# A change to a kernel

A Trainium2 kernel in raw Bass for eight cores. Each change is traced through the code before it is run; then its result is given, and at the end why.

## The inputs

From the reference program:

~~~python
D_MODEL = 1024
BATCH = 2
SEQ = 8192
DEPTH = 1
MIX_WIDTH = D_MODEL
ATTN_WIDTH = MIX_WIDTH // 2
SSM_WIDTH = MIX_WIDTH - ATTN_WIDTH
HEAD_DIM = 64
N_Q_HEADS = ATTN_WIDTH // HEAD_DIM
N_KV_HEADS = 2
KV_GROUP = N_Q_HEADS // N_KV_HEADS
WINDOW = 128
BLOCK = 128
ROPE_THETA = 500000.0
ROT_DIM = HEAD_DIM // 4
SSM_GROUP_CH = 16
N_SSM_GROUPS = SSM_WIDTH // SSM_GROUP_CH
SSM_STATE = 64
DT_MIN = 0.001
DT_MAX = 0.1
D_FF = 128 * ((8 * D_MODEL // 3 + 127) // 128)
CONV_WIDTH = 3
NORM_EPS = 1e-5
Q_COLS = N_Q_HEADS * HEAD_DIM
KV_COLS = N_KV_HEADS * HEAD_DIM
IN_COLS = Q_COLS + 2 * KV_COLS + SSM_WIDTH
MASK_VALUE = -1e30
def setup_inputs(seed: int = 0) -> dict:
    key = jax.random.key(seed)
    ks = jax.random.split(key, 28)
    f32 = jnp.float32
    nrm = lambda k, shape, s: jax.random.normal(k, shape, f32) * s
    gain = lambda k, shape: 1.0 + 0.01 * jax.random.normal(k, shape, f32)
    L_, G, P, C = DEPTH, N_SSM_GROUPS, SSM_STATE, SSM_GROUP_CH
    x = jax.random.normal(ks[0], (BATCH, SEQ, D_MODEL), f32)
    lam_im = math.pi * jnp.broadcast_to(jnp.arange(P, dtype=f32), (L_, G, P)) + 0.01 * jax.random.normal(ks[6], (L_, G, P), f32)
    log_step = jax.random.uniform(ks[7], (L_, G), f32, math.log(DT_MIN), math.log(DT_MAX))
    return {
        "x": x,
        "ln1_g": gain(ks[1], (L_, D_MODEL)),
        "w_in": nrm(ks[2], (L_, D_MODEL, IN_COLS), D_MODEL ** -0.5),
        "b_in": nrm(ks[3], (L_, IN_COLS), 0.02),
        "sinks": nrm(ks[4], (L_, N_Q_HEADS), 1.0),
        "lam_re": -0.5 + 0.01 * jax.random.normal(ks[5], (L_, G, P), f32),
        "lam_im": lam_im,
        "log_step": log_step,
        "ssm_b_re": nrm(ks[8], (L_, G, P, C), (2 * C) ** -0.5),
        "ssm_b_im": nrm(ks[9], (L_, G, P, C), (2 * C) ** -0.5),
        "ssm_c_re": nrm(ks[10], (L_, G, C, P), (2 * P) ** -0.5),
        "ssm_c_im": nrm(ks[11], (L_, G, C, P), (2 * P) ** -0.5),
        "ssm_d": nrm(ks[12], (L_, G, C), 1.0),
        "w_glu": nrm(ks[13], (L_, SSM_WIDTH, SSM_WIDTH), SSM_WIDTH ** -0.5),
        "b_glu": nrm(ks[14], (L_, SSM_WIDTH), 0.02),
        "g_attn": gain(ks[15], (L_, ATTN_WIDTH)),
        "g_ssm": gain(ks[16], (L_, SSM_WIDTH)),
        "w_out": nrm(ks[17], (L_, MIX_WIDTH, D_MODEL), MIX_WIDTH ** -0.5),
        "ln2_g": gain(ks[18], (L_, D_MODEL)),
        "w_up": nrm(ks[19], (L_, D_MODEL, 2 * D_FF), D_MODEL ** -0.5),
        "conv_w": nrm(ks[20], (L_, CONV_WIDTH, 2 * D_FF), CONV_WIDTH ** -0.5),
        "conv_b": nrm(ks[21], (L_, 2 * D_FF), 0.02),
        "w_down": nrm(ks[22], (L_, D_FF, D_MODEL), D_FF ** -0.5),
        "lnf_g": gain(ks[23], (D_MODEL,)),
    }
~~~

## The kernel

This version passes the check below. Parts that the changes do not touch are left out, as marked.

~~~python
import math
from contextlib import ExitStack
import numpy as np
import ml_dtypes
import concourse.bass as bass
import concourse.mybir as mybir
from concourse.bass_utils import run_bass_kernel_spmd
F32 = mybir.dt.float32
I32 = mybir.dt.int32
BF = mybir.dt.bfloat16
AF = mybir.ActivationFunctionType
ALU = mybir.AluOpType
AX = mybir.AxisListType
D = 1024
SEQ = 8192
QT = 2048
NH = 8
G = 32
DFF = 2816
NFC = DFF // 128
EPS = 1e-5
PI = math.pi
TWO_PI = 2.0 * math.pi
NTOK = QT + 128
NPT = 2560
class Counts:
    def __init__(self, known):
        self.n = {}
        self.value = {}
        self.known = known
    def up(self, name, event, by=1):
        self.n[name] = self.n.get(name, 0) + by
        self.value[name, event] = self.n[name]
        return by
    def of(self, name, event):
        return 1 if self.known is None else self.known.value[name, event]
    def last(self, name):
        return 1 if self.known is None else self.known.n[name]
SEMS = """consts memo w_in0 w_in1 w_in2 w_in3 w_in4 w_in5 w_vec w_pool x_in0 x_in1 x_in2 sq ln rstd hn hn_tp hnT u_acc u_out
z_tp z_act z_vec z_edge acc rope_in0 rope_in1 rope_a rope_b rope_add v_out v_tiles
ssm_in prep_v prep_a lb_b lb_a lb_x lb_tp lb pw_keep
score mx neg expo esk esk_exp den rden pT pt0 pt1 pv att att_sq att_ln att_rstd att_hn att_tp att_mix
# ... lines 43 to 48 left out
PH_A = ("w_vec w_pool sq ln rstd hn hn_tp hnT u_acc u_out z_tp z_act z_vec z_edge acc rope_a rope_b rope_add v_out v_tiles "
        "prep_v prep_a lb_b lb_a lb_x lb_tp lb pw_keep score mx neg expo esk esk_exp den rden pT pt0 pt1 pv att att_sq "
        "att_ln att_rstd att_hn att_tp att_mix").split()
PH_P = "cl_b cl_a cl ly2 kt kt_out t_zero t_put".split()
PH_C = ("arg ang sin absv cos decay coef bu_pre pre swap state st_copy bu rot_v rot_sum scan rot y_acc y_out gelu "
        "g_out y_in y_in0 y_in1 y_in2 y_in3 y_bf y_bf1 w_glu w_out").split()
PH_D = ("glu gate gated gsq gss gms gcol gstd grs mix_s proj res res_sq res_std "
        "res_rstd res_hn res_tp hn2T hs_out0 hs_out1 hs_out2 hs_out3").split()
PH_E = "wu up evac tap silu act_out wd".split()
NT = 64
NJ = 257
NA = 40
WIN = (4, 5, 6, 7, 3, 2, 1, 0)
def build_program(known):
    nc = bass.Bass("TRN2", target_bir_lowering=False)
    cnt = Counts(known)
    def din(name, shape, dt=F32):
        return nc.dram_tensor(name, list(shape), dt, kind="ExternalInput").ap()
# ... lines 67 to 100 left out
    out_d = nc.dram_tensor("out", [QT, D], F32, kind="ExternalOutput").ap()
    hs_d = nc.dram_tensor("hs", [QT, D], F32, kind="Internal").ap()
    gs_d = nc.dram_tensor("gs", [128, G, NJ], F32, kind="Internal").ap()
    es = ExitStack()
    psum = es.enter_context(nc.psum_tensor("psum", [128, 8, 512], F32))
# ... lines 106 to 108 left out
    sem = {s: es.enter_context(nc.semaphore(s)) for s in SEMS}
    def at(name, event):
        return sem[name], cnt.of(name, event)
    def end(name):
        return sem[name], cnt.last(name)
    def up(name, event, by=1):
        return sem[name], cnt.up(name, event, by)
    base = (nc.sbuf_base + 31) // 32 * 32
    top = [0]
    def f32(name, n):
        t = nc.alloc_sbuf_tensor_at(name, [128, n], F32, offset=base + 4 * top[0])
        top[0] += (n + 7) // 8 * 8
        return t[:]
    def bf(name, n):
        t = nc.alloc_sbuf_tensor_at(name, [128, n], BF, offset=base + 4 * top[0])
        top[0] += (n // 2 + 7) // 8 * 8
        return t[:]
# ... lines 126 to 144 left out
    CONSTS = [(ident_b, identb_d), (g1, g1_d), (flags, flags_d), (bub, bub_d), (ball, ball_d), (swapj, swapj_d), (maskt, mask_d), (sinkb, sink_d), (sgn, sgn_d), (dsk, dsk_d),
              (jcol, jcol_d), (bglu, bglu_d), (gmix, gmix_d), (cw, cw_d), (cb, cb_d)]
    R_Z = top[0]
# ... lines 148 to 152 left out
    R_Q = top[0]
    qTt = bf("qT", 4 * 17 * 128).rearrange("p (c t) -> p c t", c=4)
    R_K = top[0]
    kTt = bf("kT", 18 * 128)
    Vt = bf("V", 18 * 128).rearrange("p (j n) -> p j n", j=18)
    R_A = top[0]
# ... lines 159 to 164 left out
    R_T = top[0]
# ... lines 166 to 172 left out
    R_END = top[0]
# ... lines 174 to 177 left out
    def block(c, k):
        top[0] = R_Z + (c * 3 + k) * 1024
# ... lines 180 to 195 left out
    SSM_IN = [(pr["lre"], lre_d), (pr["lim"], lim_d), (pr["dt"], lstep_d)] + [
        (t.rearrange("p g c -> p (g c)"), d) for t, d in [(bs1, bs1_d), (bs2, bs2_d)]]
    top[0] = R_T
    LB = [bf(f"LB{i}", G * 128).rearrange("p (g n) -> p g n", g=G) for i in range(3)]
    btb = bf("btb", 512).rearrange("p (g c) -> p g c", g=G)
    R_W = top[0]
# ... lines 202 to 217 left out
    TT = bf("TT", G * 128).rearrange("p (g n) -> p g n", g=G)
# ... lines 219 to 223 left out
    CL = bf("CL", G * 144).rearrange("p (g n) -> p g n", g=G)
# ... lines 225 to 233 left out
    AB = f32("AB", 16)
# ... lines 235 to 244 left out
    R_H = top[0]
# ... lines 246 to 273 left out
    def by_token(t):
        return t.rearrange("p (t j) -> p j t", t=8)
# ... lines 276 to 298 left out
    UP = [(0, 410), (410, 410), (820, 410), (1230, 410), (1640, 408)]
    GC = [(0, 52), (52, 52), (104, 51), (155, 51), (206, 51)]
    def own_tile(n):
        return (0, 8) if n == 0 else (8 + 128 * (n - 1), 128)
    def bc16(t):
        return t.unsqueeze(2).to_broadcast([128, G, 16])
    WCH = [(ch, i % 6) for i, ch in enumerate((6, 7, 8, 9, 4, 14, 0, 10, 1, 11, 2, 12, 3, 13, 5))]
    def jobs(w):
        if w == 5:
            return [("r", 0, 4), ("v", 0, 5), ("r", 0, 0), ("r", 0, 1), ("t", 0, 0), ("r", 0, 2), ("r", 0, 3)]
        if w > 5:
            return [("r", 0, cj) for cj in range(5)] + [("v", 0, 5)] + [("r", 1, cj) for cj in range(4)] + [("v", 1, 5), ("r", 1, 4), ("t", 0, 0)]
        return []
    def rope_table(w, h):
        return (0, 256) if w == 5 else (256 + (w - 6) * 1024 + h * 512, 512)
    def rope_cols(w, h, cj):
        if cj == 5:
            lo, nb, nt = (4 * h, 128, 4) if w > 5 else (0, 32, 8)
            return lambda hn, dc: hn[:, dc, lo:lo + nt, 128 - nb:128], nb * nt, by_place(vT[:, 0:8 * nb])[:, lo:lo + nt, :], nt, nb
        if w == 5 and cj == 4:
            return lambda hn, dc: hn[:, dc, :, 96:128], 256, by_place(kTt[:, 0:256]), 8, 32
        if w == 5:
            return lambda hn, dc: hn[:, dc, :, 112:128], 128, by_place(qTt[:, cj, 0:128]), 8, 16
        n0 = (w - 6) * 8
        dst = qTt[:, cj, (1 + n0) * 128:(9 + n0) * 128] if cj < 4 else kTt[:, (2 + n0) * 128:(10 + n0) * 128]
        return lambda hn, dc: hn[:, dc, 4 * h:4 * h + 4, :], 512, by_place(dst)[:, 4 * h:4 * h + 4, :], 4, 128
    def by_place(t):
        return t.rearrange("p (b t) -> p t b", t=8)
    def v_tiles(w):
        return slice(0, 2) if w == 5 else slice(2 + (w - 6) * 8, 10 + (w - 6) * 8)
    def z_place(k):
        w, c = WIN[k // 4], k % 4
        if w < 6:
            return Zp[:, c, w // 2, :, w % 2 * 128:w % 2 * 128 + 128]
        return Zo[:, 8 * c:8 * c + 8, 1 + (w - 6) * 128:129 + (w - 6) * 128]
# ... lines 334 to 373 left out
    PLAN = list(order())
    assert PLAN.count(("early", 22)) == 1 and NT - NA >= 22
    def u_bank(t):
        return 6 + t % 2 if t < NA else 6
    acc_user = []
    tp_user = []
    for step, n in PLAN:
# ... lines 381 to 390 left out
        if step == "job":
            w, kind, h, cj = n
            acc_user += [("rope_a", (w, h, cj)), ("rope_b", (w, h, cj))] if kind == "r" else [("v_out" if kind == "v" else "v_tiles", (w, h))]
    acc_at = {u: k for k, u in enumerate(acc_user)}
    tp_at = {u: k for k, u in enumerate(tp_user)}
    rope_order = [k for s, k in acc_user if s == "rope_a"]
    last_acc = len(acc_user) - 1
    def h_buf(s):
        return s % 2 if s < 5 else 0
    def win_part(ch):
        c = ch - 6 if 6 <= ch < 10 else ch if ch < 6 else ch - 4
        return (winu if 6 <= ch < 10 else winq)[:, :, c * 128:(c + 1) * 128]
    def v4(t):
        return t.rearrange("p (g t c) -> p g t c", g=8, t=8)
    def lb_factors(n, second):
        gs = slice(n % 4 * 8, n % 4 * 8 + 8)
        return (pw[n // 4][second][:, gs, 7::-1].unsqueeze(3).to_broadcast([128, 8, 8, 16]),
                (bt, bt2)[second][:, gs, :].unsqueeze(2).to_broadcast([128, 8, 8, 16]))
    def cl_factors(c, second):
        gs = slice(c * 8, c * 8 + 8)
        return (pwk[second][:, gs, :].unsqueeze(3).to_broadcast([128, 8, 9, 16]),
                (cs1, cs2)[second][:, gs, :].unsqueeze(2).to_broadcast([128, 8, 9, 16]))
    def yq(g, n):
        return zq[:, g // 8, g % 8 * NJ:(g % 8 + n) * NJ].rearrange("p (g j) -> p g j", g=n)
    def angles(e, k):
        x, ki = C1[k % 2], S1[k % 2]
        e.wait_ge(*at("arg", (k, 7)))
        if k >= 2:
            e.wait_ge(*at("rot", (4 * k - 5, 1)))
        e.tensor_scalar(ki.bitcast(I32), x, 1.0 / TWO_PI, None, ALU.mult).then_inc(*up("ang", (k, 1)))
        e.wait_ge(*at("ang", (k, 1)))
        e.scalar_tensor_tensor(x, ki.bitcast(I32), -TWO_PI, x, ALU.mult, ALU.add).then_inc(*up("ang", (k, 2)))
        e.wait_ge(*at("ang", (k, 2)))
        e.tensor_scalar(x, x, PI, -PI, ALU.min, ALU.max).then_inc(*up("ang", (k, 3)))
    def pe(e):
        e.wait_ge(*end("consts"))
        def tp_bank(event):
            k = tp_at[event]
            if k >= 2:
                e.wait_ge(*at(*tp_user[k - 2]))
            return psb[4 + k % 2]
        def turn(t):
            e.wait_ge(*at("hn", t))
            o = tp_bank(("hnT", t))
            for c in range(8):
                ins = e.transpose(o[:, c * 128:(c + 1) * 128], hnb[t % 3][:, c * 128:(c + 1) * 128], ident_b)
            ins.then_inc(*up("hn_tp", t))
        def project_u(t):
            if t == 0:
                for ch in (6, 8):
                    e.wait_ge(*at("w_vec", ch))
                    e.wait_ge(*at("w_pool", ch + 1))
            e.wait_ge(*at("hnT", t))
            if t >= 2:
                e.wait_ge(*at("u_out", t - 2 if t <= NA else t - 1))
            h = hnT[h_buf(t // 8)]
            for dc in range(8):
                ins = e.matmul(ps[u_bank(t)], h[:, dc, t % 8, :], winu[:, dc, :], start=(dc == 0), stop=(dc == 7))
            ins.then_inc(*up("u_acc", t))
        def turn_u(k):
            s, c = divmod(k, 4)
            e.wait_ge(*at("u_out", 8 * s + 7))
            o = tp_bank(("z_act" if k % 2 == 0 else "z_vec", k))
            for j in range(8):
                ins = e.transpose(o[:, j * 128:(j + 1) * 128], ub[s % 2][:, c * 8 + j].rearrange("p t c -> p (t c)"), ident_b)
            ins.then_inc(*up("z_tp", k))
        def acc_bank(b):
            if b >= 4:
                e.wait_ge(*at(*acc_user[b - 4]))
            return ps[b % 4]
        def project(w, kind, h, n):
# ... lines 462 to 472 left out
            cols, num = rope_cols(w, h, n)[0:2]
            for s, ch in (("rope_a", n), ("rope_b", 6 + n)) if kind == "r" else (("v_out", 5),):
                b = acc_at[s, (w, h, n) if kind == "r" else (w, h)]
                o = acc_bank(b)
# ... lines 477 to 479 left out
        def scores(n):
            for k in range(4):
                if n == 0:
                    e.wait_ge(*at(*acc_user[last_acc - (last_acc - k) % 4]))
                else:
                    e.wait_ge(*at("expo", (n - 1, 2 * k + 1)))
                e.matmul(ps[k], ident_b, maskt[:, 0:512] if n == 1 else maskt[:, 512:1024], start=True, stop=False)
                for h in (2 * k, 2 * k + 1):
                    b0 = 64 * (h // 4)
                    ins = e.matmul(ps[k][:, (h % 2) * 256:(h % 2) * 256 + 256], qTt[b0:b0 + 64, h % 4, n * 128:(n + 1) * 128],
                                   kTt[b0:b0 + 64, n * 128:(n + 2) * 128], start=False, stop=(h % 2 == 1))
                ins.then_inc(*up("score", (n, k)))
        def turn_p(n):
            for half in range(2):
                e.wait_ge(*at("expo", (n, half * 4 + 3)))
                o = tp_bank(("pt0", n) if half == 0 else ("pt1", n))
                for i in range(8):
                    ins = e.transpose(o[:, i * 128:(i + 1) * 128], pbf[n % 2][:, half * 4 + i // 2, (i % 2) * 128:(i % 2 + 1) * 128], ident_b)
                ins.then_inc(*up("pT", (n, half)))
        def values(n):
            e.wait_ge(*at("pt0", n))
            e.wait_ge(*at("pt1", n))
            e.wait_ge(*at("att_sq", n - 1) if n > 0 else at("u_out", NA - 1))
            for h in range(8):
                for kk in range(2):
                    ins = e.matmul(ps[7][:, h * 64:(h + 1) * 64], ptb[:, h * 2 + kk, :],
                                   Vt[:, n + kk, (h // 4) * 64:(h // 4 + 1) * 64], start=(kk == 0), stop=(kk == 1))
            ins.then_inc(*up("pv", n))
        def turn_att(n):
            e.wait_ge(*at("att_hn", n))
            o = tp_bank(("att_mix", n))
            for c in range(4):
                ins = e.transpose(o[:, c * 128:(c + 1) * 128], attb[:, c * 128:(c + 1) * 128], ident_b)
            ins.then_inc(*up("att_tp", n))
# ... lines 514 to 538 left out
        def toeplitz(g4):
            e.wait_ge(*at("cl", g4 // 2))
            if g4 >= 4:
                e.wait_ge(*at("kt_out", g4 - 4))
            for j in range(4):
                g = g4 * 4 + j
                ins = e.matmul(ps[4 + g4 % 4][0:16, j * 128:(j + 1) * 128], btb[:, g, :], CL[:, g, 0:128], start=True, stop=True)
            ins.then_inc(*up("kt", g4))
        def inputs(q):
            if q >= 2 and q % 4 >= 2:
                e.wait_ge(*at("rot_v", (q - 2, 1)))
            for j in range(2):
                ins = e.matmul(ps[q % 2][:, j * 256:(j + 1) * 256], LB[0][:, 2 * q + j, :], Zo[:, 2 * q + j, 0:256], start=True, stop=True)
            ins.then_inc(*up("bu", (q, 0)))
            for j in range(2):
                for r in (0, 64):
                    ins = e.matmul(ps[2 + q % 2][r:r + 64, j * 256:(j + 1) * 256], LB[0][:, 2 * q + j, 64 - r:128 - r], Zo[:, 2 * q + j, 0:256], start=True, stop=True)
            ins.then_inc(*up("bu", (q, 1)))
# ... lines 557 to 569 left out
        def earlier_inputs(k):
            for b in range(4):
                if k > 0:
                    e.wait_ge(*at("rot_v", (4 * k - 2 + b % 2, b // 2)))
                for j in range(2):
                    g = 8 * k + 2 * b + j
                    for s in range(3):
                        num = 255 if s == 2 else 256
                        ins = e.matmul(ps[b][:, j * 256:j * 256 + num], LB[2 - s][:, g, :], Zp[:, k, s, 2 * b + j, 0:num],
                                       start=(s == 0), stop=(s == 2))
                ins.then_inc(*up("bu_pre", (k, b)))
# ... lines 581 to 596 left out
        def glu(k):
            c, m = divmod(k, 4)
            j0, nb = GC[c]
            if k >= 3:
                e.wait_ge(*at("gate", k - 3))
            for kc in range(4):
                ins = e.matmul(ps[(0, 1, 3)[k % 3]][:, 0:8 * nb], wglub[:, kc, m * 128:(m + 1) * 128],
                               ybq[kc][:, 8 * j0:8 * (j0 + nb)], start=(kc == 0), stop=(kc == 3))
            ins.then_inc(*up("glu", k))
        def square_sum(k):
            c, m = divmod(k, 4)
            e.wait_ge(*at("gsq", k))
            if m == 0 and c > 0:
                e.wait_ge(*at("gms", c - 1))
            e.matmul(ps[2][0:1, 0:8 * GC[c][1]], ones, sq2[k % 2][:, 0:8 * GC[c][1]], start=(m == 0), stop=(m == 3)).then_inc(*up("gss", k))
# ... lines 612 to 617 left out
        def oproj(n):
            t0, r = own_tile(n)
            for hf in range(2):
                if n > 0:
                    e.wait_ge(*at("res", (n - 1, hf)))
                for f in range(8):
                    m = qTt[:, f, t0 + 120:t0 + 120 + r] if f < 4 else mixS[:, f - 4, t0:t0 + r]
                    if n == 0 and f == 4 and hf == 0:
                        e.wait_ge(*end("mix_s"))
                    ins = e.matmul(ps[4 + 2 * hf + f // 4][0:r, :], m, woutb[:, f, hf * 512:(hf + 1) * 512], start=(f % 4 == 0), stop=(f % 4 == 3))
                ins.then_inc(*up("proj", (n, hf)))
        def turn_rows(n):
            r = own_tile(n)[1]
            e.wait_ge(*at("res_hn", n))
            if n >= 1:
                e.wait_ge(*at("hn2T", n - 1))
            for c in range(8):
                ins = e.transpose(psb[3][:, c * r:(c + 1) * r], hb2[n % 2][0:r, c * 128:(c + 1) * 128], ident_b[0:r, 0:r])
            ins.then_inc(*up("res_tp", n))
# ... lines 637 to 670 left out
        def square(t):
            s = t % 3
            e.wait_ge(*at(f"x_in{s}", t))
            if t >= 3:
                e.wait_ge(*at("hn_tp", t - 3))
            e.activation(hnb[s], xt[s], AF.Square, scale=1.0 / 32, accum_out=sst[s][:, 0:1]).then_inc(*up("sq", t))
            e.wait_ge(*at("sq", t))
            e.activation(sst[s][:, 1:2], sst[s][:, 0:1], AF.Ln, bias=epst).then_inc(*up("ln", t))
            e.wait_ge(*at("ln", t))
            e.activation(sst[s][:, 1:2], sst[s][:, 1:2], AF.Exp, scale=-0.5).then_inc(*up("rstd", t))
        def turned(t):
            s = t // 8
            k = tp_at["hnT", t]
            e.wait_ge(*at("hn_tp", t))
            if s >= 2:
                e.wait_ge(*at("u_acc", t - 8 if s >= 5 else t - 16))
                if t % 8 == 0 and s < 5 and jobs(WIN[s - 2]):
                    e.wait_ge(*at("acc", max(b for b, u in enumerate(acc_user) if u[1][0] == WIN[s - 2])))
            e.activation(hnT[h_buf(s)][:, :, t % 8, :], psb[4 + k % 2].rearrange("p (c t) -> p c t", c=8), AF.Copy).then_inc(*up("hnT", t))
        def expo(n, half):
            e.wait_ge(*at("neg", n))
            if n >= 2:
                e.wait_ge(*at("pT", (n - 2, half)))
            for h in range(4 * half, 4 * half + 4):
                e.activation(pbf[n % 2][:, h, :], ps[h // 2][:, h % 2 * 256:h % 2 * 256 + 256], AF.Exp, bias=negm[:, h:h + 1], scale=0.125,
                             accum_out=rsum[n % 2][:, h:h + 1]).then_inc(*up("expo", (n, h)))
# ... lines 697 to 762 left out
        def gate_weights(i):
            e.wait_ge(*at(f"wg_in{i % 3}", i))
            if i < 2:
                e.activation(wglub[:, 2 * i:2 * i + 2, :], wstD[i % 3].rearrange("p (c n) -> p c n", c=2), AF.Copy).then_inc(*up("w_glu", i))
            else:
                e.activation(woutb[:, i - 2, :], wstD[i % 3], AF.Copy, scale=gmix[:, i - 2:i - 1]).then_inc(*up("w_out", i))
# ... lines 769 to 789 left out
        def gate(k):
            c, m = divmod(k, 4)
            if k >= 3:
                e.wait_ge(*at("gsq", k - 3))
                e.wait_ge(*at("mix_s", k - 3))
            e.wait_ge(*at("glu", k))
            n = 8 * GC[c][1]
            e.activation(gs[k % 3][:, 0:n], ps[(0, 1, 3)[k % 3]][:, 0:n], AF.Sigmoid, bias=bglu[:, m:m + 1]).then_inc(*up("gate", k))
        def gate_square(k):
            n = 8 * GC[k // 4][1]
            e.wait_ge(*at("gated", k))
            if k >= 2:
                e.wait_ge(*at("gss", k - 2))
            e.activation(sq2[k % 2][:, 0:n], gs[k % 3][:, 0:n], AF.Square, scale=512.0 ** -0.5).then_inc(*up("gsq", k))
# ... lines 804 to 811 left out
        def root2(n):
            r = own_tile(n)[1]
            e.wait_ge(*at("res", (n, 1)))
            if n >= 2:
                e.wait_ge(*at("res_tp", n - 2))
            e.activation(hb2[n % 2][0:r], xr[n % 4][0:r], AF.Square, scale=1.0 / 32, accum_out=st2[n % 2][0:r, 0:1]).then_inc(*up("res_sq", n))
            e.wait_ge(*at("res_sq", n))
            e.activation(st2[n % 2][0:r, 1:2], st2[n % 2][0:r, 0:1], AF.Sqrt, bias=epst[0:r]).then_inc(*up("res_std", n))
        def turned_rows(n):
            e.wait_ge(*at("res_tp", n))
            if n == 0:
                e.activation(hn2T[:, :, 0:2], psb[3][:, 0:64].rearrange("p (c t) -> p c t", c=8)[:, :, 6:8], AF.Copy, scale=flag2).then_inc(*up("hn2T", n))
            else:
                e.activation(hn2T[:, :, (n - 1) * 128 + 2:n * 128 + 2], psb[3].rearrange("p (c t) -> p c t", c=8),
                             AF.Copy).then_inc(*up("hn2T", n))
# ... lines 827 to 833 left out
        def evac(k):
            fc, c = divmod(k, 5)
            n = UP[c][1]
            for gv, acc in enumerate((accg, accv)):
                ch = fc + gv * NFC
                e.wait_ge(*at("up", (k, gv)))
                if k >= 3:
                    e.wait_ge(*at("act_out", k - 3))
                e.activation(acc[k % 3][:, 0:n], ps[(2 * k + gv) % 8][:, 2:n + 2], AF.Identity, bias=cb[:, ch:ch + 1], scale=cw3[:, ch, 2:3]).then_inc(*up("evac", (k, gv)))
        def silu(k):
            a = accg[k % 3][:, 0:UP[k % 5][1]]
            e.wait_ge(*at("tap", (k, 0, 1)))
            e.activation(a, a, AF.Silu).then_inc(*up("silu", k))
# ... lines 847 to 861 left out
    def dve(e):
# ... lines 863 to 866 left out
        def weight(ch, s):
            e.wait_ge(*at(f"w_in{s}", ch))
            e.tensor_tensor(win_part(ch), wst[s].rearrange("p (c n) -> p c n", c=8),
                            g1.unsqueeze(2).to_broadcast([128, 8, 128]), ALU.mult).then_inc(*up("w_vec", ch))
        def norm(t):
            s = t % 3
            e.wait_ge(*at("rstd", t))
            e.tensor_scalar(hnb[s], xt[s], sst[s][:, 1:2], None, ALU.mult).then_inc(*up("hn", t))
        def u_out(t):
            s = t // 8
            e.wait_ge(*at("u_acc", t))
            if s >= 2 and t % 8 == 0:
                e.wait_ge(*at("z_tp", 4 * (s - 2) + 3))
            e.scalar_tensor_tensor(ub[s % 2][:, :, t % 8, :], bub.rearrange("p (g c) -> p g c", g=G), flags[:, WIN[s] // 2:WIN[s] // 2 + 1],
                                   ps[u_bank(t)].rearrange("p (g c) -> p g c", g=G), ALU.mult, ALU.add).then_inc(*up("u_out", t))
        def rope(w, h, cj):
            i = rope_order.index((w, h, cj))
            num = rope_cols(w, h, cj)[1]
            b = acc_at["rope_a", (w, h, cj)]
            c_, s_ = rct[:, 0:num], rst[:, 0:num]
            if w == 5 and cj < 4:
                c_, s_ = (t[:, 0:256].rearrange("p (t b) -> p t b", t=8)[:, :, 16:32] for t in (rct, rst))
            e.wait_ge(*at("rope_in0", (w, h)))
            e.wait_ge(*at("rope_in1", (w, h)))
            if i >= 2:
                e.wait_ge(*at("rope_add", rope_order[i - 2]))
            for s, ps_b, dst, bias, tab in (("rope_a", b, tA, ball[:, cj:cj + 1], c_), ("rope_b", b + 1, tB, ball[:, 5 + cj:6 + cj], s_)):
                e.wait_ge(*at("acc", ps_b))
                o, x = dst[i % 2][:, 0:num], ps[ps_b % 4][:, 0:num]
                if w == 5 and cj < 4:
                    o, x = (t.rearrange("p (t b) -> p t b", t=8) for t in (o, x))
                e.scalar_tensor_tensor(o, x, bias, tab, ALU.add, ALU.mult).then_inc(*up(s, (w, h, cj)))
        def value(w, kind, h):
            if kind == "v":
# ... lines 901 to 912 left out
        def maxima(n):
            for k in range(4):
                e.wait_ge(*at("score", (n, k)))
            e.reduce_max(mx, psum[:, 0:4, :].rearrange("p a (h k) -> p (a h) k", h=2), AX.X).then_inc(*up("mx", n))
            e.wait_ge(*at("mx", n))
            if n > 0:
                e.wait_ge(*at("expo", (n - 1, 7)))
            e.scalar_tensor_tensor(negm, mx, -0.125, nsink, ALU.mult, ALU.min).then_inc(*up("neg", n))
            e.wait_ge(*at("neg", n))
            if n >= 2:
                e.wait_ge(*at("den", n - 2))
            e.tensor_tensor(esk[n % 2], sinkb, negm, ALU.add).then_inc(*up("esk", n))
        def denominators(n):
            e.wait_ge(*at("esk_exp", n))
            e.tensor_tensor(rden[n % 2], rsum[n % 2], esk[n % 2], ALU.add).then_inc(*up("den", n))
            e.wait_ge(*at("den", n))
            e.reciprocal(rden[n % 2], rden[n % 2]).then_inc(*up("rden", n))
        def heads(n):
            e.wait_ge(*at("pv", n))
            e.wait_ge(*at("rden", n))
            if n > 0:
                e.wait_ge(*at("att_hn", n - 1))
            e.tensor_tensor(att.rearrange("p (h d) -> p h d", h=8), ps[7].rearrange("p (h d) -> p h d", h=8),
                            rden[n % 2].unsqueeze(2).to_broadcast([128, 8, 64]), ALU.mult).then_inc(*up("att", n))
            e.wait_ge(*at("att", n))
            e.scalar_tensor_tensor(ps[7], att, 1.0 / 512, att, ALU.mult, ALU.mult, accum_out=ass).then_inc(*up("att_sq", n))
        p = pr
        def step(ins, event=None):
            key = event if event is not None else ("step", cnt.n.get("prep_v", 0))
            ins.then_inc(*up("prep_v", key))
            e.wait_ge(*at("prep_v", key))
        def wrap(x, ki):
            step(e.tensor_scalar(ki.bitcast(I32), x, 1.0 / TWO_PI, None, ALU.mult))
            step(e.scalar_tensor_tensor(x, ki.bitcast(I32), -TWO_PI, x, ALU.mult, ALU.add))
            step(e.tensor_scalar(x, x, PI, -PI, ALU.min, ALU.max))
        def b9(t):
            return t.unsqueeze(2).to_broadcast([128, G, 9])
# ... lines 950 to 1024 left out
        def weight_quarter(n):
            if n == 0:
                e.tensor_copy(btb, bt).then_inc(*up("prep_v", "btb"))
            if n > 0:
                e.wait_ge(*at("lb_x", n - 1))
            e.tensor_tensor(v4(X1), *lb_factors(n, 0), ALU.mult).then_inc(*up("lb_a", n))
# ... lines 1031 to 1092 left out
        def earlier(k):
# ... lines 1094 to 1099 left out
            for gi in range(8):
                e.wait_ge(*at("bu_pre", (k, gi // 2)))
                F = ps[gi // 2][:, gi % 2 * 256:gi % 2 * 256 + 256]
# ... lines 1103 to 1111 left out
        def rotate(q):
            k, j = divmod(q, 4)
            i = k % 2
            e.wait_ge(*at("bu", (q, 0)))
            e.tensor_tensor(tm1[q % 2], ps[q % 2].rearrange("p (g j) -> p g j", g=2), C1[i][:, 2 * j:2 * j + 2, 2:258], ALU.mult).then_inc(*up("rot_v", (q, 0)))
            e.wait_ge(*at("bu", (q, 1)))
            if q > 0:
                e.wait_ge(*at("rot_sum", q - 1))
            e.tensor_tensor(tm2, ps[2 + q % 2].rearrange("p (g j) -> p g j", g=2), S1[i][:, 2 * j:2 * j + 2, 2:258], ALU.mult).then_inc(*up("rot_v", (q, 1)))
            e.wait_ge(*at("rot_v", (q, 1)))
            e.tensor_tensor(tm1[q % 2], tm1[q % 2], tm2, ALU.add).then_inc(*up("rot_sum", q))
# ... lines 1123 to 1127 left out
            e.tensor_copy(wv[:, :, 0:1], st[:, 2 * j:2 * j + 2].unsqueeze(2)).then_inc(*up("st_copy", q))
            e.wait_ge(*at("rot_sum", q))
            for n in range(2):
                g = 2 * q + n
                e.tensor_tensor_scan(wv[:, n, 1:NJ], rho8[:, g:g + 1].to_broadcast([128, 256]), tm1[q % 2][:, n, :], st[:, 2 * j + n:2 * j + n + 1],
                                     ALU.mult, ALU.add).then_inc(*up("scan", (q, n)))
            e.wait_ge(*at("st_copy", q))
            e.wait_ge(*at("scan", (q, 1)))
            if q >= 2:
                e.wait_ge(*at("y_acc", (q - 2, 1)))
            e.tensor_tensor(P1[q % 2], wv, C1[i][:, 2 * j:2 * j + 2, 1:258], ALU.mult).then_inc(*up("rot", (q, 0)))
            e.tensor_tensor(P2[q % 2], wv, S1[i][:, 2 * j:2 * j + 2, 1:258], ALU.mult).then_inc(*up("rot", (q, 1)))
        def y_out(q):
            for j in range(2):
                g = 2 * q + j
                e.wait_ge(*at("y_acc", (q, j)))
                e.scalar_tensor_tensor(yq(g, 1)[:, 0], Zo[:, g, 0:NJ], dsk[:, g:g + 1], ps[4 + (q % 2) * 2 + j][:, 0:NJ],
                                       ALU.mult, ALU.add).then_inc(*up("y_out", (q, j)))
        for k in range(4):
            earlier(k)
            if 0 < k < 3:
                angles(e, k + 1)
            for q in range(4 * k, 4 * k + 4):
                rotate(q)
                if q % 4 >= 1:
                    scan(q - 1)
                if q == 2:
                    angles(e, 1)
                if q % 4 >= 2:
                    y_out(q - 2)
            scan(4 * k + 3)
            y_out(4 * k + 2)
            y_out(4 * k + 3)
        by_tokens(e, 3, 96, 128)
        for s in PH_C:
            e.wait_ge(*end(s))
        e.memset(ones, 1.0).then_inc(*up("gated", "ones"))
        def gated(k):
            c, m = divmod(k, 4)
            j0, nb = GC[c]
            e.wait_ge(*at("gate", k))
            g = gs[k % 3][:, 0:8 * nb].rearrange("p (j t) -> p j t", t=8)
            y = by_token(yrow[m])[:, j0:j0 + nb, :]
            e.tensor_tensor(g, g, y, ALU.mult).then_inc(*up("gated", k))
        def sums(c):
            j0, nb = GC[c]
            e.wait_ge(*at("gss", 4 * c + 3))
            e.tensor_copy(srow[0:1, 8 * j0:8 * (j0 + nb)], ps[2][0:1, 0:8 * nb]).then_inc(*up("gms", c))
        for k in range(20):
            gated(k)
            if k % 4 == 1 and k > 4:
                sums(k // 4 - 1)
        sums(4)
        e.wait_ge(*at("gstd", 1))
        e.reciprocal(scol[0:8, 0:1], scol[0:8, 0:1]).then_inc(*up("grs", 0))
        e.reciprocal(scol[:, 1:17], scol[:, 1:17]).then_inc(*up("grs", 1))
        def resid(n):
            s = n % 4
            r = own_tile(n)[1]
            e.wait_ge(*at(f"xr_in{s}", n))
            if n == 0:
                e.wait_ge(*at("grs", 1))
            for hf in range(2):
                h = xr[s][0:r, hf * 512:(hf + 1) * 512]
                e.wait_ge(*at("proj", (n, hf)))
                e.scalar_tensor_tensor(h, ps[5 + 2 * hf][0:r, :], scol[0:r, n:n + 1], h, ALU.mult, ALU.add).then_inc(*up("res", (n, hf, "ssm")))
                e.wait_ge(*at("res", (n, hf, "ssm")))
                e.tensor_tensor(h, ps[4 + 2 * hf][0:r, :], h, ALU.add).then_inc(*up("res", (n, hf)))
        def norm2(n):
            s = n % 2
            r = own_tile(n)[1]
            e.wait_ge(*at("res_std", n))
            e.reciprocal(st2[s][0:r, 1:2], st2[s][0:r, 1:2]).then_inc(*up("res_rstd", n))
            e.wait_ge(*at("res_rstd", n))
            e.scalar_tensor_tensor(hb2[s][0:r], xr[n % 4][0:r], st2[s][0:r, 1:2], g2[0:r], ALU.mult, ALU.mult).then_inc(*up("res_hn", n))
        e.wait_ge(*at("g2_in", "all"))
        for n in range(18):
            if n < 17:
                resid(n)
            if n >= 1:
                norm2(n - 1)
        for s in PH_D:
            e.wait_ge(*end(s))
        def taps(k, gv):
            fc, c = divmod(k, 5)
            n = UP[c][1]
            ch = fc + gv * NFC
            a = (accg, accv)[gv][k % 3][:, 0:n]
            e.wait_ge(*at("evac", (k, gv)))
            for i in range(2):
                e.scalar_tensor_tensor(a, ps[(2 * k + gv) % 8][:, 1 - i:n + 1 - i], cw3[:, ch, 1 - i:2 - i], a, ALU.mult, ALU.add).then_inc(*up("tap", (k, gv, i)))
                e.wait_ge(*at("tap", (k, gv, i)))
        for k in range(5 * NFC):
            for gv in range(2):
                taps(k, gv)
        for s in PH_E:
            e.wait_ge(*end(s))
        e.wait_ge(*end("lnf_in"))
        for n in range(16):
            s = n % 2
            e.wait_ge(*at(f"hr_in{s}", n))
            if n >= 2:
                e.wait_ge(*at(f"out_w{s}", n - 2))
            for hf in range(2):
                cols = slice(hf * 512, (hf + 1) * 512)
                e.wait_ge(*at("down", (n, hf)))
                e.tensor_tensor(ob[s][:, cols], ps[s * 2 + hf], hr[s][:, cols], ALU.add).then_inc(*up("fin", (n, hf)))
            e.wait_ge(*at("fin_std", n))
            e.reciprocal(st3[s][:, 1:2], st3[s][:, 1:2]).then_inc(*up("fin_rstd", n))
            e.wait_ge(*at("fin_rstd", n))
            e.scalar_tensor_tensor(ob[s], ob[s], st3[s][:, 1:2], lnf, ALU.mult, ALU.mult).then_inc(*up("fin_out", n))
    def pool(e):
        e.wait_ge(*end("consts"))
        for ch, s in WCH:
            if ch in (6, 8):
                continue
            e.wait_ge(*at(f"w_in{s}", ch))
            e.tensor_tensor(win_part(ch), wst[s].rearrange("p (c n) -> p c n", c=8),
                            g1.unsqueeze(2).to_broadcast([128, 8, 128]), ALU.mult).then_inc(*up("w_pool", ch))
        for step, n in PLAN:
            if step == "job" and n[1] == "r":
                w, kind, h, cj = n
                num, dst, nt, nb = rope_cols(w, h, cj)[1:]
                r = rope_order.index((w, h, cj))
                e.wait_ge(*at("rope_b", (w, h, cj)))
                a, b = (t[r % 2][:, 0:num].rearrange("p (t b) -> p t b", t=nt) for t in (tA, tB))
                e.tensor_tensor(dst, a, b, ALU.add).then_inc(*up("rope_add", (w, h, cj)))
            if step == "weight":
                e.wait_ge(*at("prep_v", ("pw", 2)))
                if n > 0:
                    e.wait_ge(*at("lb_x", n - 1))
                e.tensor_tensor(v4(X2), *lb_factors(n, 1), ALU.mult).then_inc(*up("lb_b", n))
                e.wait_ge(*at("lb_b", n))
                e.wait_ge(*at("lb_a", n))
                if n >= 2:
                    e.wait_ge(*at("lb_tp", n - 2))
                e.tensor_tensor(xb[n % 2], X1.rearrange("p (g n) -> p g n", g=8), X2.rearrange("p (g n) -> p g n", g=8), ALU.subtract).then_inc(*up("lb_x", n))
            if step == "keep":
                e.wait_ge(*at("lb_x", 11))
                for i in range(2):
                    e.tensor_copy(pwk[i], pw[0][i]).then_inc(*up("pw_keep", i))
        for s in PH_A:
            e.wait_ge(*end(s))
        e.memset(TT, 0.0).then_inc(*up("t_zero", "all"))
        for s in PH_C:
            e.wait_ge(*end(s))
        for k in range(20):
            c, m = divmod(k, 4)
            j0, nb = GC[c]
            e.wait_ge(*at("gated", k))
            e.tensor_copy(mixS[:, m, 8 * j0:8 * (j0 + nb)], gs[k % 3][:, 0:8 * nb]).then_inc(*up("mix_s", k))
        for s in PH_D:
            e.wait_ge(*end(s))
        def weight_up(fc):
            e.wait_ge(*at("wu_in", fc))
            if fc >= 2:
                e.wait_ge(*at("up", (5 * fc - 6, 1)))
            e.tensor_copy(wub[fc % 2], wus).then_inc(*up("wu", fc))
        def weight_down(f):
            e.wait_ge(*at("wd_in", f))
            e.tensor_copy(wdb[:, f, :], wds).then_inc(*up("wd", f))
        weight_up(0)
        weight_up(1)
        for k in range(5 * NFC):
            fc, c = divmod(k, 5)
            t0, n = UP[c]
            if c == 0 and 0 < fc < NFC - 1:
                weight_up(fc + 1)
            if c == 2:
                weight_down(fc)
            e.wait_ge(*at("silu", k))
            e.wait_ge(*at("tap", (k, 1, 1)))
            e.tensor_tensor(actT[:, fc, t0:t0 + n], accg[k % 3][:, 0:n], accv[k % 3][:, 0:n], ALU.mult).then_inc(*up("act_out", k))
    def by_tokens(e, k, p0, p1):
        if k < 3:
            e.wait_ge(*at("y_in", k))
        else:
            for p in range(p0, p1, 32):
                e.wait_ge(*at(f"y_in{p // 32}", 12 + p // 32))
        src, dst = by_token(yrow[k][p0:p1]), ybq[k][p0:p1].rearrange("p (j t) -> p j t", t=8)
        if p0 == 0:
            e.activation(dst, src, AF.Copy).then_inc(*up("y_bf", (k, p0)))
        else:
            e.tensor_copy(dst, src).then_inc(*up("y_bf1", (k, p0)))
    def sp(e):
        for dst, src in CONSTS[0:4]:
            e.dma_start(out=dst, in_=src).then_inc(*up("consts", "all", 16))
        def xload(t):
            s = t % 3
            if t >= 3:
                e.wait_ge(*at("hn", t - 3))
            e.dma_start(out=xt[s], in_=xw[8 * WIN[t // 8] + t % 8]).then_inc(*up(f"x_in{s}", t, 16))
        def wload(i):
            ch, s = WCH[i]
            if i >= 6:
                c0 = WCH[i - 6][0]
                e.wait_ge(*at("w_vec" if c0 in (6, 8) else "w_pool", c0))
            e.dma_start(out=wst[s], in_=win[ch]).then_inc(*up(f"w_in{s}", ch, 16))
        for i in range(4):
            wload(i)
        for t in range(3):
            xload(t)
        for dst, src in CONSTS[4:]:
            e.dma_start(out=dst, in_=src).then_inc(*up("consts", "all", 16))
        for t in range(3, NT):
            if 5 <= t < 16:
                wload(t - 1)
            if t == 9:
                for dst, src in SSM_IN:
                    e.dma_start(out=dst, in_=src).then_inc(*up("ssm_in", "all", 16))
            if t in TABLES:
                table_load(e, *TABLES[t])
            xload(t)
        for s in PH_A:
            e.wait_ge(*end(s))
        for dst, src in ((cs1, cs1_d), (cs2, cs2_d)):
            e.dma_start(out=dst.rearrange("p g c -> p (g c)"), in_=src).then_inc(*up("cl_in", "all", 16))
        e.wait_ge(*at("cl", 3))
        for r in (0, 64):
            e.dma_start(out=LY2[r:r + 64], in_=CL[64 - r:128 - r, :, 16:144]).then_inc(*up("ly2", "all", 16))
        e.wait_ge(*end("kt_out"))
        e.wait_ge(*end("t_zero"))
        for s in range(8):
            e.dma_start(out=TT[s * 16:(s + 1) * 16, :, s * 16:128], in_=Kt[0:16, :, 0:128 - s * 16]).then_inc(*up("t_put", "all", 16))
        def gate_weights(i):
            if i >= 3:
                e.wait_ge(*at("w_glu" if i < 5 else "w_out", i - 3))
            src = wglu_v[:, 2 * i:2 * i + 2, :] if i < 2 else wout_v[:, i - 2, :]
            e.dma_start(out=wstD[i % 3].rearrange("p (c n) -> p c n", c=2) if i < 2 else wstD[i % 3], in_=src).then_inc(*up(f"wg_in{i % 3}", i, 16))
        gs_v = gs_d.rearrange("(t c) g n -> c g t n", t=8)
        for k in range(3):
            e.wait_ge(*at("gelu", 4 * k + 3))
            e.dma_start(out=gs_d[:, 8 * k:8 * k + 8, :], in_=yq(8 * k, 8)).then_inc(*up("g_out", k, 16))
            e.wait_ge(*at("g_out", k))
            for g in range(8):
                e.dma_start(out=yrow[k][16 * g:16 * g + 16].rearrange("p (t n) -> p t n", t=8), in_=gs_v[:, 8 * k + g]).then_inc(*up("y_in", k, 16))
        e.wait_ge(*at("rot", (11, 1)))
        for i in range(3):
            gate_weights(i)
        for q in range(12, 16):
            e.wait_ge(*at("gelu", q))
            e.dma_start(out=gs_d[:, 2 * q:2 * q + 2, :], in_=yq(2 * q, 2)).then_inc(*up("g_out", q, 16))
            e.wait_ge(*at("g_out", q))
            for g in (2 * q, 2 * q + 1):
                e.dma_start(out=z3[16 * (g - 24):16 * (g - 24) + 16].rearrange("p (t n) -> p t n", t=8), in_=gs_v[:, g]).then_inc(*up(f"y_in{q - 12}", q, 16))
            for i in range(3 * (q - 11), min(10, 3 * (q - 11) + 3)):
                gate_weights(i)
        e.wait_ge(*at("w_out", 8))
        e.dma_start(out=g2, in_=g2_d).then_inc(*up("g2_in", "all", 16))
        for s in PH_C:
            e.wait_ge(*end(s))
        def rload(n):
            if n >= 4:
                e.wait_ge(*at(f"hs_out{n % 4}", n - 4) if n > 4 else at("res_hn", 0))
                if n > 4:
                    e.wait_ge(*at("res_hn", n - 4))
            if n == 0:
                e.dma_start(out=xr[0][0:8], in_=xh_d).then_inc(*up("xr_in0", n, 16))
            else:
                e.dma_start(out=xr[n % 4], in_=xo_d[(n - 1) * 128:n * 128, :]).then_inc(*up(f"xr_in{n % 4}", n, 16))
        for n in range(4):
            rload(n)
        for n in range(17):
            if n > 0:
                e.wait_ge(*at("res", (n, 1)))
                e.dma_start(out=hs_d[(n - 1) * 128:n * 128, :], in_=xr[n % 4]).then_inc(*up(f"hs_out{n % 4}", n, 16))
            if 4 <= n + 3 < 17:
                rload(n + 3)
        for s in PH_D:
            e.wait_ge(*end(s))
        for fc in range(NFC):
            if fc:
                e.wait_ge(*at("wu", fc - 1))
            e.dma_start(out=wus.rearrange("p c n -> p (c n)"), in_=wup_d[fc]).then_inc(*up("wu_in", fc, 16))
            if fc:
                e.wait_ge(*at("wd", fc - 1))
            e.dma_start(out=wds, in_=wd_v[:, fc, :]).then_inc(*up("wd_in", fc, 16))
        for s in PH_E:
            e.wait_ge(*end(s))
        e.dma_start(out=lnf, in_=lnf_d).then_inc(*up("lnf_in", "all", 16))
        for n in range(16):
            if n >= 2:
                e.wait_ge(*at("fin", (n - 2, 1)))
            e.dma_start(out=hr[n % 2], in_=hs_d[n * 128:(n + 1) * 128, :]).then_inc(*up(f"hr_in{n % 2}", n, 16))
            if n >= 1:
                e.wait_ge(*at("fin_out", n - 1))
                e.dma_start(out=out_d[(n - 1) * 128:n * 128, :], in_=ob[(n - 1) % 2]).then_inc(*up(f"out_w{(n - 1) % 2}", n - 1, 16))
        e.wait_ge(*at("fin_out", 15))
        e.dma_start(out=out_d[15 * 128:16 * 128, :], in_=ob[1]).then_inc(*up("out_w1", 15, 16))
        e.wait_ge(*end("out_w0"))
        e.wait_ge(*end("out_w1"))
    TABLES = {12: (5, 0), 25: (6, 0), 29: (6, 1), 33: (7, 0), 37: (7, 1)}
    def table_load(e, w, h):
        c0, num = rope_table(w, h)
        if w > 5:
            before = {(6, 0): (5, 0, 3), (6, 1): (6, 0, 4), (7, 0): (6, 1, 4), (7, 1): (7, 0, 4)}[w, h]
            e.wait_ge(*at("rope_b", before))
        e.dma_start(out=rct[:, 0:num], in_=ropec_d[:, c0:c0 + num]).then_inc(*up("rope_in0", (w, h), 16))
        e.dma_start(out=rst[:, 0:num], in_=ropes_d[:, c0:c0 + num]).then_inc(*up("rope_in1", (w, h), 16))
    with nc.Block() as block:
        block.tensor(pe)
        block.scalar(act)
        block.vector(dve)
        block.gpsimd(pool)
        block.sync(sp)
    es.close()
    return nc, cnt
def build_nc():
    return build_program(build_program(None)[1])[0]
def _host_inputs(inp):
    f32 = np.float32
    x = np.asarray(inp["x"], f32)
    w_in = np.asarray(inp["w_in"], f32)[0]
    b_in = np.asarray(inp["b_in"], f32)[0]
    def pcol(v):
        return np.ascontiguousarray(np.asarray(v, f32).reshape(-1, 128).T)
    cols = []
    zero_col = -1
    for j in range(4):
        cols += list(range(j * 64, j * 64 + 64)) + list(range((4 + j) * 64, (4 + j) * 64 + 64))
    cols += list(range(512, 640)) + list(range(640, 768)) + list(range(768, 1280))
    def partner(base):
        c = [zero_col] * 64
        for i in range(8):
            c[i] = base + 8 + i
            c[8 + i] = base + i
        return c
    for j in range(4):
        cols += partner(j * 64) + partner((4 + j) * 64)
    cols += partner(512) + partner(576)
    cols = np.array(cols)
    w_ext = np.concatenate([w_in, np.zeros((D, 1), f32)], axis=1)
    b_ext = np.concatenate([b_in, np.zeros((1,), f32)])
    win = np.ascontiguousarray(w_ext[:, cols].reshape(8, 128, 15, 128).transpose(2, 1, 0, 3).reshape(15, 128, 1024))
    ball = pcol(b_ext[cols])
    shared = dict(
        win=win, ball=np.ascontiguousarray(np.concatenate([ball[:, 0:5], ball[:, 10:15], ball[:, 5:6]], 1)),
        bub=np.ascontiguousarray(np.broadcast_to(b_in[768:1280][None, :], (128, 512))).astype(f32), g1=pcol(inp["ln1_g"][0]),
        identb=np.eye(128, dtype=f32).astype(ml_dtypes.bfloat16),
        swapj=np.roll(np.eye(128, dtype=f32), 64, axis=1),
    )
    sinks = np.asarray(inp["sinks"], f32)[0]
    shared["sinkb"] = np.ascontiguousarray(np.broadcast_to(sinks[None, :], (128, 8))).astype(f32)
    lre = np.asarray(inp["lam_re"], f32)[0].T
    lim = np.asarray(inp["lam_im"], f32)[0].T
    shared["lre"] = np.ascontiguousarray(np.concatenate([lre, lre], 0))
    shared["lim"] = np.ascontiguousarray(np.concatenate([lim, lim], 0))
    shared["lstep"] = np.ascontiguousarray(np.broadcast_to(np.asarray(inp["log_step"], f32)[0][None, :], (128, G))).astype(f32)
    shared["sgn"] = np.concatenate([-np.ones((64, 1), f32), np.ones((64, 1), f32)], 0)
    bre = np.asarray(inp["ssm_b_re"], f32)[0].transpose(1, 0, 2).reshape(64, G * 16)
    bim = np.asarray(inp["ssm_b_im"], f32)[0].transpose(1, 0, 2).reshape(64, G * 16)
    shared["bs1"] = np.ascontiguousarray(np.concatenate([bre, bim], 0))
    shared["bs2"] = np.ascontiguousarray(np.concatenate([bim, bre], 0))
    cre = np.asarray(inp["ssm_c_re"], f32)[0].transpose(2, 0, 1).reshape(64, G * 16)
    cim = np.asarray(inp["ssm_c_im"], f32)[0].transpose(2, 0, 1).reshape(64, G * 16)
    shared["cs1"] = np.ascontiguousarray(np.concatenate([cre, cim], 0))
    shared["cs2"] = np.ascontiguousarray(np.concatenate([cim, cre], 0))
    dsk = np.asarray(inp["ssm_d"], f32)[0].T
    shared["dsk"] = np.ascontiguousarray(np.tile(dsk, (8, 1)))
    shared["jcol"] = np.ascontiguousarray(np.broadcast_to(np.arange(-1, 257, dtype=f32)[None, :], (128, 258)))
    shared["wglu"] = np.ascontiguousarray(np.asarray(inp["w_glu"], f32)[0])
    shared["bglu"] = pcol(inp["b_glu"][0])
    shared["wout"] = np.ascontiguousarray(np.asarray(inp["w_out"], f32)[0])
    shared["gmix"] = pcol(np.concatenate([np.asarray(inp["g_attn"], f32)[0], np.asarray(inp["g_ssm"], f32)[0]]))
    shared["g2"] = np.ascontiguousarray(np.broadcast_to(np.asarray(inp["ln2_g"], f32)[0][None, :], (128, D))).astype(f32)
    wu = np.asarray(inp["w_up"], f32)[0].reshape(8, 128, 2, NFC, 128)
    shared["wup"] = np.ascontiguousarray(wu.transpose(3, 1, 0, 2, 4).reshape(NFC, 128, 2048))
    cwv = np.asarray(inp["conv_w"], f32)[0]
    shared["cw"] = np.ascontiguousarray(cwv.T.reshape(44, 128, 3).transpose(1, 0, 2).reshape(128, 132))
    shared["cb"] = pcol(inp["conv_b"][0])
    shared["wdown"] = np.ascontiguousarray(np.asarray(inp["w_down"], f32)[0])
    shared["lnf"] = np.ascontiguousarray(np.broadcast_to(np.asarray(inp["lnf_g"], f32)[None, :], (128, D))).astype(f32)
    qi = np.arange(128)[:, None]
    kj = np.arange(256)[None, :]
    diff = qi + 128 - kj
    band = (diff >= 0) & (diff < 128)
    m_gen = np.where(band, 0.0, -1e30).astype(f32)
    m_first = np.where(band & (kj >= 128), 0.0, -1e30).astype(f32)
    inv_freq = (500000.0 ** (-np.arange(8, dtype=np.float64) * 2.0 / 16.0))
    def by_place(n):
        return (np.arange(n // 8)[None, :] * 8 + np.arange(8)[:, None]).reshape(-1)
    rows = np.concatenate([-256 + by_place(256), by_place(1024), 1024 + by_place(1024)])
    maps = []
    for c in range(8):
        b, q = divmod(c, 4)
        xwv = np.zeros((8, 1024, D), f32)
        fl = np.zeros((128, 4), f32)
        for k in range(4):
            qq = q - 3 + k
            if qq >= 0:
                xwv[2 * k:2 * k + 2] = x[b, qq * QT:(qq + 1) * QT].reshape(2, 1024, D)
                fl[:, k] = 1.0
        xwv = np.ascontiguousarray(xwv.reshape(8, 128, 8, D).transpose(0, 2, 1, 3).reshape(64, 128, D))
        xh = np.zeros((8, D), f32)
        if q > 0:
            xh[:] = x[b, q * QT - 8:q * QT]
        pos = (q * QT + rows).astype(np.float64)
        ang = (pos[None, :].astype(np.float32) * inv_freq[:, None].astype(np.float32)).astype(np.float64)
        cs, sn = np.cos(ang).astype(f32), np.sin(ang).astype(f32)
        rc = np.ones((128, 2304), f32)
        rs = np.zeros((128, 2304), f32)
        for b0 in (0, 64):
            rc[b0:b0 + 8] = cs
            rc[b0 + 8:b0 + 16] = cs
            rs[b0:b0 + 8] = -sn
            rs[b0 + 8:b0 + 16] = sn
        m = dict(shared)
        m.update(xw=xwv, xo=np.ascontiguousarray(x[b, q * QT:(q + 1) * QT]), xh=xh, flags=fl, ropec=rc, ropes=rs,
                 mask=np.ascontiguousarray(np.concatenate([m_first if q == 0 else m_gen] * 2 + [m_gen] * 2, 1)).astype(ml_dtypes.bfloat16))
        maps.append(m)
    return maps
_NC_CACHE = {}
def kernel(**inputs):
    maps = _host_inputs(inputs)
    if "nc" not in _NC_CACHE:
        _NC_CACHE["nc"] = build_nc()
    nc = _NC_CACHE["nc"]
    res = run_bass_kernel_spmd(nc, maps, core_ids=list(range(8)))
    out = np.zeros((2, SEQ, D), np.float32)
    for c in range(8):
        b, q = divmod(c, 4)
        out[b, q * QT:(q + 1) * QT] = np.asarray(res.results[c]["out"], np.float32)
    return out
~~~

## The check

Each version is built for the chip and then run in the instruction-level simulator with its race detector on. The run must end, and the outputs must be finite and agree with the reference within bounds. A version can fail by a data race, a semaphore race, a deadlock, NaN or inf, wrong values, a read of memory that it has not written, or a refusal by the build. The simulator fills memory that was never written with NaN and refuses most reads of bytes that still belong to an earlier tile. The race detector takes semaphore waits and drains, with what follows from them, as order. Queue order serves between TensorE's matmuls and transposes, except in the row-tile case below; on another engine it does not order a compute instruction's write after an earlier compute instruction's read, whatever the distance. It also counts as data races, when nothing orders them, two engines on one PSUM bank and 32-partition quadrant, reads included; two matmuls from different row tiles of one tiling mode into one bank and quadrant; and two Pool instructions in which different Q7 cores both read or both write the same 16 partitions, the cores being counted from each operand's start partition. A wait on an engine's compute instruction covers its earlier compute instructions. Most reads of SBUF or PSUM bytes last written under another tensor's name are refused, padding included.

## Change 1, to the kernel above

~~~diff
--- before.py
+++ after.py
@@ -1244,6 +1244,7 @@
             e.wait_ge(*at(f"w_in{s}", ch))
             e.tensor_tensor(win_part(ch), wst[s].rearrange("p (c n) -> p c n", c=8),
                             g1.unsqueeze(2).to_broadcast([128, 8, 128]), ALU.mult).then_inc(*up("w_pool", ch))
+        table_load(e, 5, 0)
         for step, n in PLAN:
             if step == "job" and n[1] == "r":
                 w, kind, h, cj = n
@@ -1252,6 +1253,8 @@
                 e.wait_ge(*at("rope_b", (w, h, cj)))
                 a, b = (t[r % 2][:, 0:num].rearrange("p (t b) -> p t b", t=nt) for t in (tA, tB))
                 e.tensor_tensor(dst, a, b, ALU.add).then_inc(*up("rope_add", (w, h, cj)))
+                if (w, h, cj) in NEXT:
+                    table_load(e, *NEXT[w, h, cj])
             if step == "weight":
                 e.wait_ge(*at("prep_v", ("pw", 2)))
                 if n > 0:
@@ -1335,8 +1338,6 @@
             if t == 9:
                 for dst, src in SSM_IN:
                     e.dma_start(out=dst, in_=src).then_inc(*up("ssm_in", "all", 16))
-            if t in TABLES:
-                table_load(e, *TABLES[t])
             xload(t)
         for s in PH_A:
             e.wait_ge(*end(s))
@@ -1416,12 +1417,9 @@
         e.dma_start(out=out_d[15 * 128:16 * 128, :], in_=ob[1]).then_inc(*up("out_w1", 15, 16))
         e.wait_ge(*end("out_w0"))
         e.wait_ge(*end("out_w1"))
-    TABLES = {12: (5, 0), 25: (6, 0), 29: (6, 1), 33: (7, 0), 37: (7, 1)}
+    NEXT = {(5, 0, 3): (6, 0), (6, 0, 4): (6, 1), (6, 1, 4): (7, 0), (7, 0, 4): (7, 1)}
     def table_load(e, w, h):
         c0, num = rope_table(w, h)
-        if w > 5:
-            before = {(6, 0): (5, 0, 3), (6, 1): (6, 0, 4), (7, 0): (6, 1, 4), (7, 1): (7, 0, 4)}[w, h]
-            e.wait_ge(*at("rope_b", before))
         e.dma_start(out=rct[:, 0:num], in_=ropec_d[:, c0:c0 + num]).then_inc(*up("rope_in0", (w, h), 16))
         e.dma_start(out=rst[:, 0:num], in_=ropes_d[:, c0:c0 + num]).then_inc(*up("rope_in1", (w, h), 16))
     with nc.Block() as block:
~~~

### Trace

1. The hunks in order.
 - Pool: `table_load(e, 5, 0)` is added after the weight loop; it writes `rct`, `rst` columns 0:256 and raises `rope_in0`, `rope_in1` by 16.
 - Pool, after each `rope_add`: `table_load(e, *NEXT[w, h, cj])` for four keys.
 - SP: the `TABLES` loads are removed.
 - `TABLES` becomes `NEXT`; `table_load` loses `e.wait_ge(*at("rope_b", before))`.

2. Is `NEXT` defined when used? It is assigned in `build_program` before `nc.Block()`, and `pool` runs from `block.gpsimd(pool)` afterwards. The closure resolves, as `TABLES` did.

3. Operand legality. `rct[:, 0:num]` is F32 by its use with F32 tables, and `ropec_d` is declared by `din`, whose default is F32. No cast or transpose is involved. The Trainium skill's DMA page says a DMA issued from GpSimd is SWDGE and that all 16 engines post the +1, so a total of 16 per load holds.

4. Counting. `rope_in0` events in code order on Pool: (5,0), then one after each key. `Counts.of` gives values 16, 32, 48, 64, 80, provided Pool meets the keys in that order. Of the ropes, `jobs(5)` gives cj 4, then 0..3, so (5,0,3) last. `jobs(6)` gives (6,0,0..4), v, (6,1,0..3), v, (6,1,4), t. `jobs(7)` likewise. The order of windows in PLAN is hidden, but WIN ends with nothing above 5 after 7, and the old loads ran 5, 6, 7. In full, `jobs(5)` starts `("r",0,4), ("v",0,5), ("r",0,0)...`, ending `("r",0,3)`: (5,0,3) is the last rope of w 5. The value is consistent.

5. Write after read on `rct`. The old wait was `rope_b` of `before`, on SP. Now Pool issues the load after `e.wait_ge(*at("rope_b", (w, h, cj)))` for the same key: NEXT keys are (5,0,3)→(6,0), (6,0,4)→(6,1), (6,1,4)→(7,0), (7,0,4)→(7,1), identical to the removed dictionary inverted. The wait stands on Pool's own stream before the `tensor_tensor`, so the DMA is issued after it. VectorE's `rope_b` completion covers its earlier instructions, `rope_a` included, hence the reads of both `rct` and `rst` are finished. The removed wait is replaced.

6. Does a later rope of the same half read the table after the load? For (6,0): ropes are cj 0..4, the last being (6,0,4). For (6,1): cj 0..3, then v, then (6,1,4), the last. For (7,0): (7,0,4) is last. For w 5, cj 3 is last, after cj 4. All readers precede.

7. Is a semaphore race possible, with two loads in flight sharing `rope_in0`? Load (6,0) is issued after `rope_b` (5,0,3), which itself followed VectorE's `wait_ge(rope_in0, 16)` and `rope_in1`. So the former load has landed before the next is issued. For (7,1), `rope_b` (7,0,4) followed the wait for 64. Each increment stands behind the preceding wait, on a single issuing engine now.

8. Deadlock? VectorE's first rope (6,0,0) waits for `rope_in0` 32, raised by a Pool load that needs `rope_b` (5,0,3) and Pool reaching that place in PLAN. Pool runs PLAN in order; ahead of that load are rope jobs and perhaps "weight" and "keep" steps. A "weight" on Pool waits `prep_v ("pw",2)`, `lb_x`, `lb_a` from VectorE and `lb_tp` from TensorE. VectorE follows an order derived from the same plan, though its dispatch is hidden. If a weight step precedes (5,0,3) in PLAN, it is likewise earlier on VectorE, if that order is followed. Moreover Pool already had to deliver `rope_add` (i-2) for VectorE's rope i, so Pool lag was bounded already.

9. How tight is the new coupling? Rope (6,0,0) previously needed `rope_add` two back, that is (5,0,2). Now it needs Pool past (5,0,3), whose `rope_add` waits only for `rope_b` (5,0,3). A weight step in between would matter only if Pool's wait there needed something VectorE emits after (6,0,0); the load is issued directly after the add, before any later step. Steps before (5,0,3) lie also before it in VectorE's plan unless that engine shifts them.

10. The first load stands after the weight loop. That loop waits for `w_in` up to chunk 5, loaded by SP at t=15 (`wload(14)`). That SP point needs `hn` of 11 and the reuse of slot 2 by `w_pool` of WCH[8], no rope. The first w 5 rope comes after window 5's turns at t≥16. SP's xloads no longer wait on rope. No cycle.

11. Initial `rct` space: does an earlier occupant write it? Old load ran at t=12 with no wait of its own, so the region was free by then. The later Pool issue is no earlier in any harmful way. Phase end: PH_A lacks `rope_in`, but the ropes waited for each load.

12. Pool's DMA beside `rope_add`: the load touches `rct`/`rst`, not `tA`, `tB` or `dst`, so an add still running is no conflict.

13. Forecast: riskiest is the (6,0) overwrite of `rct`, closed by Pool's `rope_b` (5,0,3) wait. The remaining doubt is VectorE's hidden order. A pass is expected.

Verdict before the run: it passes the check (chance of passing: 87 in 100).

### Result

The version passed the check.

## Why change 1 passed

A near version deadlocked:

~~~text
DeadlockException: Deadlock detected!
simulate(): machine quiescent with 5 timeline(s) still parked — deadlock:
  Core 0: DVE waits for PL, PL waits for DVE.
  Core 0: DVE is stuck at I-9988 (EventSemaphore, just before kernel.py:898): rope_in0 (Sem126) is 16 and must be >= 80. PL I-13269 (DMACopy, kernel.py:1424) would add 16, but comes 10 instructions after I-13259, where PL is stuck; 3 more instructions would add to it.
  Core 0: PL is stuck at I-13259 (EventSemaphore, just before kernel.py:1254): rope_b (Sem129) is 0 and must be >= 1. DVE I-9993 (TensorScalarPtr, kernel.py:898) would add 1, but comes 5 instructions after I-9988, where DVE is stuck; 24 more instructions would add to it.
[cut]
~~~

From that version to this one:

~~~diff
--- before.py
+++ after.py
@@ -1245,4 +1245,5 @@
             e.tensor_tensor(win_part(ch), wst[s].rearrange("p (c n) -> p c n", c=8),
                             g1.unsqueeze(2).to_broadcast([128, 8, 128]), ALU.mult).then_inc(*up("w_pool", ch))
+        table_load(e, 5, 0)
         for step, n in PLAN:
             if step == "job" and n[1] == "r":
@@ -1338,6 +1339,4 @@
                 for dst, src in SSM_IN:
                     e.dma_start(out=dst, in_=src).then_inc(*up("ssm_in", "all", 16))
-            if t == 12:
-                table_load(e, 5, 0)
             xload(t)
         for s in PH_A:
~~~

The easiest place to break was the value assigned to `rope_in0` and `rope_in1`. `Counts.up` numbers events in the order in which the engine bodies are traced, and `block.gpsimd(pool)` precedes `block.sync(sp)`. `table_load(e, 5, 0)` now stands in `pool`, before `for step, n in PLAN:`. It is therefore both first numbered (16) and first executed, with the four `NEXT` loads at 32, 48, 64 and 80.

The near version left that load in `sp` at `t == 12`. Its four Pool loads took 16 to 64, so (5,0) became 80 although it ran first. The message fits. DVE is stuck with `rope_in0` at 16, "must be >= 80". PL I-13269 and 3 more instructions would supply the other 64. PL is stuck at I-13259 on `rope_b` >= 1, which DVE I-9993 would raise only after I-9988. The rule comes from the code: a counted wait for one event (`at`, not `end`, which waits for the total) holds only if tracing order and execution order agree.

Overwriting `rct` and `rst` is also ordered: Pool's `e.wait_ge(*at("rope_b", (w, h, cj)))` precedes each `NEXT` load, and the `NEXT` pairs are the removed `before` pairs inverted.

On a chip. No chip run of this version is shown, and a pass in the simulator leaves that open.

The trace in hindsight. The forecast was right. Step 4 decided it: "(5,0), then one after each key" gives 16, 32, 48, 64, 80. It did not say that numbering follows tracing order across engines, which is what broke the near version. Steps 5 to 7 close the table overwrite.

Step 10 is false in "window 5's turns at t≥16": `WIN[1]` is 5, so its tiles are t = 8 to 15. The finding of no cycle stands, since `hn` 11 needs no rope.

Step 8 is false in listing `lb_x` among the counts that come from VectorE: Pool's own `ALU.subtract` raises it, with `up("lb_x", n)`. A "weight" step's wait on `lb_x` is therefore met by Pool's preceding "weight" step, and the step's argument does not suffer.

Steps 4, 8 and 9 rested on the left-out PLAN order and VectorE dispatch, and step 11 on the left-out layout of `rct`. The pass settles these doubts for the simulator.

To carry over. When a counted event moves between engines in a kernel whose wait values are numbered while tracing, check that tracing order across engine bodies matches the order in which the increments run.
